# Transformer layer stack: state-space mixer, grouped attention, neighbourhood attention, squared-ReLU MLP

A Trainium2 kernel in raw Bass, and a series of changes to it. Each change is traced through the code, then its result is given.

The kernel walks a list of weight units from `plan()`; each unit is a 128 by 2048 weight tile brought by DMA into one of three `raw` slots and split into a high part `whi` on the scalar engine and a low part `wlo` on the vector engine. `b_half` multiplies the tile with activations that are also held in halves (`A1h`/`A1l` or `A2h`/`A2l`), accumulating in a main PSUM bank, and the evacuation adds the result to the residual `XR` or feeds a generator that `step` advances as the units go by. A `Turner` normalises `XR` by chunks of 512 columns, transposes each chunk through the side PSUM banks, applies the gains and refills `A1h` and `A1l`. Five queues, one per engine, are built in program order; `put` returns a semaphore count for an entry that signals, and an entry waits for exactly the counts it was handed. Lists such as `main_free`, `side_free` and `xr_tok` carry those counts from the last user of a buffer to the next.

## The inputs

The reference program's inputs, by name, type and shape:

~~~text
x: float32 [1, 256, 2048]
positions: int32 [1, 256]
ln_g: float32 [2, 2048]
ln_b: float32 [2, 2048]
a_w_in: float32 [1, 2048, 10304]
a_conv_w: float32 [1, 4, 6144]
a_conv_b: float32 [1, 6144]
a_dt_bias: float32 [1, 64]
a_log: float32 [1, 64]
a_d: float32 [1, 64]
a_norm_w: float32 [1, 4096]
a_w_out: float32 [1, 4096, 2048]
kv_w: float32 [2048, 512]
kv_b: float32 [512]
b_w_in: float32 [1, 2048, 4096]
b_q_bias: float32 [1, 2048]
b_sinks: float32 [1, 32]
b_w_out: float32 [1, 2048, 2048]
norm_mix_2: float32 [1, 2048]
norm_mlp_2: float32 [1, 2048]
na_w_qkv_2: float32 [1, 2048, 6144]
na_q_gain_2: float32 [1, 128]
na_k_gain_2: float32 [1, 128]
na_rel_bias_2: float32 [1, 16, 15, 31]
na_w_o_2: float32 [1, 2048, 2048]
ml_w_up_2: float32 [0, 2048, 8192]
ml_conv_w_2: float32 [0, 4, 4096]
ml_conv_b_2: float32 [0, 4096]
ml_w_q_2: float32 [0, 1024, 4, 4]
ml_w_k_2: float32 [0, 1024, 4, 4]
ml_w_v_2: float32 [0, 1024, 4, 4]
ml_w_ig_2: float32 [0, 12288, 8]
ml_b_ig_2: float32 [0, 8]
ml_w_fg_2: float32 [0, 12288, 8]
ml_b_fg_2: float32 [0, 8]
ml_out_norm_2: float32 [0, 4096]
ml_skip_2: float32 [0, 4096]
ml_w_down_2: float32 [0, 4096, 2048]
mlp_w1_2: float32 [1, 2048, 8192]
mlp_w2_2: float32 [1, 8192, 2048]
~~~

## The kernel

This version passes the check below. Parts that the changes do not touch are left out, as marked.

~~~python
from contextlib import ExitStack
import numpy as np
import concourse.bass as bass
from concourse import mybir
P = 128
D = 2048
T = 256
NT = T // P
KT = D // P
ND = D // 512
D_INNER = 4096
NH_S = 64
NG = 8
HG = NH_S // NG
CONV_DIM = 6144
DT_COL = D_INNER + CONV_DIM
X_COL = D_INNER
B_COL = 2 * D_INNER
C_COL = 2 * D_INNER + NG * P
KVH = 4
QPK = 8
NAH = 16
GRID_W = 64
WIN_H = 8
WIN_W = 16
HID = 8192
QT = 4
ALPHA = float(np.float32(4.0 ** 0.25))
EPS = 1e-5
RMS_EPS = 1e-6
NEG = -1e30
NA_SCALE = float(np.float32(P ** -0.5))
QUANT = 12288.0
ALU = mybir.AluOpType
ACT = mybir.ActivationFunctionType
AX_X = mybir.AxisListType.X
# ... lines 37 to 40 left out
C_NORMW = 96
C_CONV = C_NORMW + 32
C_DTB = C_CONV + 48 * 5
C_ALOG = C_DTB + 1
C_QG = C_ALOG + 1
C_KG = C_QG + 1
C_SINK = C_KG + 1
C_DSK = C_SINK + 32
NCOL = C_DSK + NH_S
K_ID, K_TRI, K_ATT, K_FREQ = 0, 128, 512, 896
NCON = 904
def plan():
    u = []
    def b(tag, w, col):
        return [("B", tag + (i,), w, 4 * i, col) for i in range(4)]
    def out_proj(g):
        return [("B", ("ao", g, nb), "a_w_out", 4 * g, nb * 512) for nb in range(ND)]
    for g in range(NG):
        if g == 0:
            z = b(("z", g), "a_w_in", 0)
            u += z[:3] + [("A", ("dt",), "a_w_in", DT_COL)] + z[3:]
        u.append(("A", ("B", g), "a_w_in", B_COL + g * P))
        u.append(("A", ("C", g), "a_w_in", C_COL + g * P))
        u += [("A", ("x", g, i), "a_w_in", X_COL + g * 512 + i * P) for i in range(4)]
        if g:
            u += b(("z", g), "a_w_in", g * 512)
            u += out_proj(g - 1)
    u += out_proj(NG - 1)
    u += b(("kv", 0), "kv_w", 0)
    gates = [("A", ("g", j, i), "b_w_in", D + j * 512 + i * P) for j in range(KVH) for i in range(4)]
    for j, n in enumerate((2, 2, 4, 8)):
        u += b(("q", j), "b_w_in", j * 512) + gates[:n]
        gates = gates[n:]
    for nb in range(ND):
        u += b(("bo", nb), "b_w_out", nb * 512)
    for kind, j in (("nv", 0), ("nk", 0), ("nq", 0), ("nv", 1), ("nk", 1), ("nq", 1), ("nv", 2), ("nk", 2),
                    ("nq", 2), ("nk", 3), ("nq", 3), ("nv", 3)):
        u += b((kind, j), "na_w_qkv_2", {"nq": 0, "nk": D, "nv": 2 * D}[kind] + j * 512)
    for nb in range(ND):
        u += b(("no", nb), "na_w_o_2", nb * 512)
    for s in range(QT):
        first = 4 if s == 0 else 0
        if first:
            u += b(("upb",), "mlp_w1_2", 0)
        u += [("A", ("up", s, i), "mlp_w1_2", (16 * s + i) * P) for i in range(first, 16)]
        u += [("B", ("down", s, nb, i), "mlp_w2_2", 16 * s + 4 * i, nb * 512) for nb in range(ND) for i in range(4)]
    return u
# ... lines 88 to 95 left out
class Lines:
    def __init__(self, nc, ctx):
        self.nc, self.ctx = nc, ctx
        self.q = {e: [] for e in ("sync", "act", "dve", "pe", "pool")}
        self.n = {}
    def sem(self, name):
        s = self.ctx.enter_context(self.nc.semaphore(name))
        self.n[name] = 0
        return (name, s)
    def put(self, eng, fn, after, sem=None, by=1):
        waits = {}
        for w in after:
            for name, s, v in (w if isinstance(w, list) else [w]):
                if v > waits.get(name, (s, 0))[1]:
                    waits[name] = (s, v)
        self.q[eng].append((fn, waits, sem, by))
        if sem is None:
            return []
        self.n[sem[0]] += by
        return [(sem[0], sem[1], self.n[sem[0]])]
    def run(self, eng, e):
        seen = {}
        for fn, waits, sem, by in self.q[eng]:
            for name, (s, v) in waits.items():
                if seen.get(name, 0) < v:
                    e.wait_ge(s, v)
                    seen[name] = v
            r = fn(e)
            if sem is not None:
                r.then_inc(sem[1], by)
def stack_kernel(nc, wst, xT, xtok, pos, cols, rows, nabias, consts, out, dbg=None, upto=None):
    units = plan()
    if upto is not None:
        units = units[:upto]
    NU = len(units)
    scratch = nc.dram_tensor("cum_scratch", [NH_S, T], F32, kind="Internal").ap()
    with ExitStack() as ctx:
        L = Lines(nc, ctx)
        def sb(name, shape, dt=F32):
            return ctx.enter_context(nc.sbuf_tensor(name, shape, dt))
        s_raw = [L.sem(f"s_raw{i}") for i in range(3)]
        s_hi, s_lo, s_mm = L.sem("s_hi"), L.sem("s_lo"), L.sem("s_mm")
        s_act, s_dve, s_pe, s_pool = L.sem("s_act"), L.sem("s_dve"), L.sem("s_pe"), L.sem("s_pool")
        s_out = L.sem("s_out")
        raw = sb("raw", [P, 3, 2048])
        whi = sb("whi", [P, 3, 2048], F32R)
        wlo = sb("wlo", [P, 3, 2048], F32R)
        A1h = sb("A1h", [P, KT, T], F32R)
        A1l = sb("A1l", [P, KT, T], F32R)
        A2h = sb("A2h", [P, KT, T], F32R)
        A2l = sb("A2l", [P, KT, T], F32R)
        XR = sb("XR", [P, NT, D])
        CO = sb("CO", [P, NCOL])
        KO = sb("KO", [P, NCON])
        SM = sb("SM", [P, 512])
        W = sb("W", [P, 11904])
        bank = [ctx.enter_context(nc.psum_tensor(f"bank{i}", [P, 512], F32)) for i in range(8)]
        def A(fn, *after):
            return L.put("act", fn, after, s_act)
        def V(fn, *after):
            return L.put("dve", fn, after, s_dve)
        def G(fn, *after):
            return L.put("pool", fn, after, s_pool)
        def M(fn, *after, sig=False):
            return L.put("pe", fn, after, s_pe if sig else None)
        def load_dma(dst, src, sem, *after):
            return L.put("sync", lambda e: e.dma_start(dst, src), after, sem, 16)
        def dma(dst, src, name, *after):
            return load_dma(dst, src, L.sem(name), *after)
        def act(out_, in_, func, *after, **kw):
            return A(lambda e: e.activation(out_, in_, func, **kw), *after)
        def tt(out_, a, b, op, *after):
            return V(lambda e: e.tensor_tensor(out_, a, b, op), *after)
        def ts(out_, a, s1, s2, op0, op1, *after):
            if s2 is None:
                return V(lambda e: e.tensor_scalar(out_, a, s1, None, op0), *after)
            return V(lambda e: e.tensor_scalar(out_, a, s1, s2, op0, op1), *after)
        def stt(out_, a, s, b, op0, op1, *after):
            return V(lambda e: e.scalar_tensor_tensor(out=out_, in0=a, scalar=s, in1=b, op0=op0, op1=op1), *after)
        def ttr(out_, a, b, scale, init, op0, op1, acc, *after):
            return V(lambda e: e.tensor_tensor_reduce(out=out_, in0=a, in1=b, scale=scale, scalar=init,
                                                      op0=op0, op1=op1, accum_out=acc), *after)
        def vcopy(out_, in_, *after):
            return V(lambda e: e.tensor_copy(out_, in_), *after)
        def transpose(out_, in_, *after, sig=False, n=P):
            return M(lambda e: e.transpose(out_, in_, KO[0:n, K_ID:K_ID + n]), *after, sig=sig)
        def mm(out_, lhsT, rhs, start, stop, *after, sig=False):
            return M(lambda e: e.matmul(out_, lhsT, rhs, start=start, stop=stop), *after, sig=sig)
        def rsqrt(dst, src, n, *after):
            return G(lambda e: e.tensor_tensor(dst, src, SM[:, S_MH:S_MH + n], ALU.pow), *after)
        S_MH = 0
        S_COS = 8
        S_SIN = 40
        S_BN = 72
        S_MV = 120
        S_RS = 124
        S_NB = 126
        S_R2 = 128
        S_SS = 130
        S_A = 132
        S_G2N, S_B2N = 160, 176
        S_T = 192
        N_SUM2 = 248 + 4
        main_free = [[], [], [], []]
        side = [bank[4 + i] for i in range(4)]
        side_free = [[] for _ in range(4)]
        nxt_bank = [0]
        nxt_side = [0]
        def side_bank():
            nxt_side[0] += 1
            return nxt_side[0] % 4
        def main_bank():
            b = nxt_bank[0] % 4
            nxt_bank[0] += 1
            return b
        k = V(lambda e: e.memset(W[:, 4096:4096 + 384], 0.0))
        for _ in range(5):
            mm(side[3][:, 0:T], W[:, 4096:4096 + P], W[:, 4096 + P:4096 + P + T], True, True, k)
        raw_tok, hi_tok, lo_tok, mm_tok, w_tok = {}, {}, {}, {}, {}
        def load(u):
            if u < NU:
                raw_tok[u] = load_dma(raw[:, u % 3, :], wst[u], s_raw[u % 3],
                                      *([hi_tok[u - 3], lo_tok[u - 3]] if u >= 3 else []))
        def hi(u):
            if u < NU and u not in hi_tok:
                s = u % 3
                hi_tok[u] = L.put("act", lambda e: e.activation(whi[:, s, :], raw[:, s, :], ACT.Copy),
                                  [raw_tok[u], mm_tok[u - 3]], s_hi)
        def lo(u):
            if u < NU and u not in lo_tok:
                s = u % 3
                lo_tok[u] = L.put("dve", lambda e: e.tensor_tensor(wlo[:, s, :], raw[:, s, :], whi[:, s, :],
                                                                   ALU.subtract),
                                  [raw_tok[u], hi_tok[u], mm_tok[u - 3]], s_lo)
                w_tok[u] = [hi_tok[u] + lo_tok[u]] * 4
        t_mh = V(lambda e: e.memset(SM[:, S_MH:S_MH + 8], -0.5))
        a1_tok = [[[], []] for _ in range(KT)]
        a2_tok = [[[], []] for _ in range(KT)]
        s_x0 = [L.sem(f"s_x0_{k}") for k in range(4)]
        s_w = [[L.sem(f"s_w{u}_{k}") for k in range(4)] for u in range(4)]
        xs_tok, w_piece = [], {}
        def load_piece(u, k):
            w_piece[u, k] = load_dma(raw[:, u % 3, k * 512:(k + 1) * 512], wst[u][:, k * 512:(k + 1) * 512], s_w[u][k],
                                     *([hi_tok[u - 3], lo_tok[u - 3]] if u >= 3 else []))
        def split_piece(u, k, high=True, low=True):
            w_in, wh, wl = (b[:, u % 3, k * 512:(k + 1) * 512] for b in (raw, whi, wlo))
            if high:
# ... lines 243 to 248 left out
        def load_x(c):
            xc_tok[c] = dma(W[:, c * 1024:(c + 1) * 1024], xT[:, c * 1024:(c + 1) * 1024], f"s_ld_x{c}")
# ... lines 251 to 294 left out
        def signalled(fn, after=()):
            return L.put("pe", fn, after, s_mm)
# ... lines 297 to 309 left out
        def b_half(u, t, b, ah, al, kt0, toks, first, last, ks=range(4)):
            s = u % 3
            o = bank[b][:, :]
            for k in ks:
                h, low = ah[:, kt0 + k, t * P:(t + 1) * P], al[:, kt0 + k, t * P:(t + 1) * P]
                wh, wl = whi[:, s, k * 512:(k + 1) * 512], wlo[:, s, k * 512:(k + 1) * 512]
                w = [w_tok[u][k], toks[kt0 + k][t]]
                if k == 0 and first:
                    w.append(main_free[b])
                mm(o, h, wh, first and k == 0, False, *w)
                mm(o, low, wh, False, False)
                if k < 3:
                    mm(o, h, wl, False, False)
                else:
                    done = signalled(lambda e, o=o, h=h, wl=wl: e.matmul(o, h, wl, start=False, stop=last))
                    if t == 1:
                        mm_tok[u] = done
                    return done
        def add_to_residual(nb, t, b, done, scale=1.0, factor=None):
            x = XR[:, t, nb * 512:(nb + 1) * 512]
            if factor is not None:
                k = stt(x, bank[b][:, :], factor[:, t:t + 1], x, ALU.mult, ALU.add, done, xr_tok[t][nb], r3_tok[0])
            elif scale == 1.0:
                k = tt(x, bank[b][:, :], x, ALU.add, done, xr_tok[t][nb])
            else:
                k = stt(x, x, scale, bank[b][:, :], ALU.mult, ALU.add, done, xr_tok[t][nb])
            main_free[b] = k
            xr_tok[t][nb] = k
        bn_tok = [[None] * ND for _ in range(NT)]
        def bn_piece(nb, t):
            bn_tok[t][nb] = V(lambda e: e.bn_stats(out=SM[:, S_BN + t * 24 + nb * 6:S_BN + t * 24 + nb * 6 + 6],
                                                   in_=XR[:, t, nb * 512:(nb + 1) * 512]), xr_tok[t][nb])
        ss_tok = [[None] * ND for _ in range(NT)]
        def square_piece(nb, t, junk, *after):
            ss_tok[t][nb] = act(junk, XR[:, t, nb * 512:(nb + 1) * 512], ACT.Square, xr_tok[t][nb], *after,
                                accum_out=SM[:, S_A + 4 * t + nb:S_A + 4 * t + nb + 1])
        def rms_rstd(t, dst, eps):
            k = V(lambda e: e.tensor_reduce(SM[:, S_SS + t:S_SS + t + 1], SM[:, S_A + 4 * t:S_A + 4 * t + 4],
                                            axis=AX_X, op=ALU.add), *ss_tok[t])
            k = ts(SM[:, S_SS + t:S_SS + t + 1], SM[:, S_SS + t:S_SS + t + 1], 1.0 / D, eps, ALU.mult, ALU.add, k)
            return rsqrt(SM[:, dst + t:dst + t + 1], SM[:, S_SS + t:S_SS + t + 1], 1, k, t_mh)
        tr_tok = [None] * ND
        class Turner:
            def __init__(self, norm, src, g, b, wtmp, *after):
                self.norm_piece, self.src, self.g, self.b, self.after = norm, src, g, b, after
                self.tmp = [W[:, wtmp + i * 512:wtmp + (i + 1) * 512] for i in range(2)]
                self.free = [[], []]
                self.n_tok = {}
            def norm(self, n):
                if n < 2 * ND:
                    self.n_tok[n] = self.norm_piece(n // 2, n % 2)
            def turn(self, n):
                c, t = n // 2, n % 2
                tmp = self.tmp[t]
                self.e = []
                for pr in range(2):
                    b = (2 * n + pr) % 4
                    for i in range(2):
                        f = (2 * pr + i) * P
                        pt = transpose(side[b][:, i * P:(i + 1) * P], self.src(t, c)[:, f:f + P], self.n_tok[n],
                                       side_free[b], t_ko, sig=True)
                    for i in range(2):
                        k = 4 * c + 2 * pr + i
                        o, x = tmp[:, (2 * pr + i) * P:(2 * pr + i + 1) * P], side[b][:, i * P:(i + 1) * P]
                        e = self.affine(o, x, k, pr == 1, pt, self.free[t])
                    side_free[b] = e
                    self.e += e
                tr_tok[c] = pt
            def affine(self, o, x, k, on_act, *after):
                g, b = self.g[:, k:k + 1], self.b[:, k:k + 1] if self.b is not None else None
                if on_act:
                    return act(o, x, ACT.Identity, *after, *self.after, scale=g, bias=0.0 if b is None else b)
                if b is None:
                    return ts(o, x, g, None, ALU.mult, ALU.bypass, *after, *self.after)
                return ts(o, x, g, b, ALU.mult, ALU.add, *after, *self.after)
            def halve(self, n):
                c, t = n // 2, n % 2
                tmp = self.tmp[t].rearrange("p (k c) -> p k c", k=4)
                h, low = A1h[:, 4 * c:4 * c + 4, t * P:(t + 1) * P], A1l[:, 4 * c:4 * c + 4, t * P:(t + 1) * P]
                th = act(h, tmp, ACT.Copy, self.e)
                tl = tt(low, tmp, h, ALU.subtract, th, self.e)
                self.free[t] = tl
                for k in range(4 * c, 4 * c + 4):
                    a1_tok[k][t] = th + tl
            def norms(self, c):
                for t in range(NT):
                    self.norm(2 * c + t)
            def quarter(self, c):
                if c >= ND:
                    return
                for pr in range(2):
                    n = 2 * c + pr
                    bk = side[n % 4]
                    for i in range(2):
                        for t in range(NT):
                            pt = transpose(bk[:, i * T + t * P:i * T + (t + 1) * P],
                                           self.src(t, c)[:, (2 * pr + i) * P:(2 * pr + i + 1) * P],
                                           self.n_tok[2 * c + t], side_free[n % 4], sig=True)
                    for i in range(2):
                        k = 4 * c + 2 * pr + i
                        e = self.affine(self.tmp[pr][:, i * T:(i + 1) * T], bk[:, i * T:(i + 1) * T], k,
                                        pr == 1 or c == 1, pt, self.free[pr])
                    side_free[n % 4] = e
                    k = 4 * c + 2 * pr
                    tmp = self.tmp[pr].rearrange("p (k c) -> p k c", k=2)
                    th = act(A1h[:, k:k + 2, :], tmp, ACT.Copy, e)
                    tl = tt(A1l[:, k:k + 2, :], tmp, A1h[:, k:k + 2, :], ALU.subtract, th, e)
                    self.free[pr] = tl
                    a1_tok[k] = a1_tok[k + 1] = [th + tl] * 2
                tr_tok[c] = pt
        def ln_stats(t):
            k = V(lambda e: e.bn_aggr(out=SM[:, S_MV + 2 * t:S_MV + 2 * t + 2],
                                      in_=SM[:, S_BN + 24 * t:S_BN + 24 * t + 24]), *bn_tok[t])
            k = ts(SM[:, S_RS + t:S_RS + t + 1], SM[:, S_MV + 2 * t + 1:S_MV + 2 * t + 2], EPS, None,
                   ALU.add, ALU.bypass, k)
            stat_tok[t] = rsqrt(SM[:, S_RS + t:S_RS + t + 1], SM[:, S_RS + t:S_RS + t + 1], 1, k, t_mh)
        def ln_chunk(c, t):
            x = XR[:, t, c * 512:(c + 1) * 512]
            if t == 1 or c == 0:
                k = ts(x, x, SM[:, S_MV + 2 * t:S_MV + 2 * t + 1], SM[:, S_RS + t:S_RS + t + 1],
                       ALU.subtract, ALU.mult, stat_tok[t], xr_tok[t][c])
            else:
                if c == 1:
                    mean_tok[0] = stt(SM[:, S_NB + t:S_NB + t + 1], SM[:, S_MV + 2 * t:S_MV + 2 * t + 1], -1.0,
                                      SM[:, S_RS + t:S_RS + t + 1], ALU.mult, ALU.mult, stat_tok[t])
                k = act(x, x, ACT.Identity, stat_tok[t], mean_tok[0], xr_tok[t][c],
                        scale=SM[:, S_RS + t:S_RS + t + 1], bias=SM[:, S_NB + t:S_NB + t + 1])
            xr_tok[t][c] = k
            return k
        stat_tok = [None, None]
        mean_tok = [None]
        def layernorm(g, b, wtmp, *after):
            return Turner(ln_chunk, lambda t, c: XR[:, t, c * 512:(c + 1) * 512], g, b, wtmp, *after)
        def affine_residual(layer, wrow, wjunk, *after):
            srow = [L.sem(f"s_row{layer}_{i}") for i in range(2)]
            junk_free = []
            ld = {}
            def rowload(c, *free):
                i = c % 2
                for n in range(2):
# ... lines 450 to 477 left out
        W_CUM, W_E = 0, 2048
        W_XDT, W_XD, W_ZS, W_Y = 5120, 6144, 7168, 8192
        W_CBM, W_XF = 9216, 9600
        W_DTS = 11136
# ... lines 482 to 501 left out
                def post():
                    xf_tok[slot] = act(xf[slot], xf[slot], ACT.Silu, k)
                return post
            return late
        def dt_stage(banks, done):
# ... lines 507 to 551 left out
            side_free[1] = k
            dts_tok.append(k)
        def per_head(ap):
            return ap.unsqueeze(2).broadcast_to([P, HG, 64])
        def cum_load(g):
            if g < NG:
                cum_tok[g] = dma(W[:, W_CUM:W_CUM + 2048],
                                 scratch.rearrange("h t -> (h t)").unsqueeze(0)[:, g * 2048:(g + 1) * 2048]
                                 .partition_broadcast(P), f"s_cum{g}", cum_dram[0], cum_free[0], x_staged)
        cum_tok = {}
        cum_free = [[]]
        def ssd(g):
            cum = W[:, W_CUM:W_CUM + 2048]
            E = W[:, W_E:W_E + 3072]
            dif = {}
            late = {0: 2, 1: 2}.get(g, 0)
            plan_dif = {0: {6: (0, 1), 7: (2, 3), 8: (4, 5), 9: (6, 7)}, 1: {6: (0, 1, 2), 7: (3, 4, 5), 8: (6, 7)}}.get(
                g, {1: (0,), 2: (1,), 3: (2,), 4: (3,), 5: (4, 5), 6: (6, 7)})
            def differences(heads):
                for h in heads:
                    c = W_DTS + 256 + g * HG + h
                    act(E[:, h * 384:h * 384 + T], cum[:, h * T:(h + 1) * T], ACT.Relu,
                        cum_tok[g], dts_tok[0], m_free[0], scale=-1.0, bias=W[:, c:c + 1])
                    dif[h] = act(E[:, h * 384 + T:(h + 1) * 384], cum[:, h * T + P:(h + 1) * T], ACT.Relu,
                                 scale=-1.0, bias=W[:, c + 64:c + 65])
                    cum_free[0] = dif[h]
            def decays(hh):
                e4 = E[:, hh * 1536:(hh + 1) * 1536]
                return act(e4, e4, ACT.Exp, dif[4 * hh + 3], scale=-1.0)
            def masked(hh, e):
                m = E[:, hh * 1536:(hh + 1) * 1536].rearrange("p (h c) -> p h c", h=4)
                return tt(m, m, mask_t.unsqueeze(1).broadcast_to([P, 4, 384]), ALU.mult, e, kcb)
            def heads_out(hh, m):
# ... lines 585 to 591 left out
                return k
            def by_head(ap):
                return ap.rearrange("p (h c) -> p h c", h=HG)
            y = [W[:, W_Y + t * 512:W_Y + (t + 1) * 512] for t in range(NT)]
# ... lines 596 to 710 left out
        SMR = sb("SMR", [P, 16], F32R)
# ... lines 712 to 723 left out
        W_KT, W_V, W_QTK, W_QT, W_O, W_GS = 0, 1024, 1536, 2560, 3584, 4608
        W_S, W_QB, W_KVB = 6656, 10880, 11392
        W_KD = 9728
# ... lines 727 to 741 left out
            def f(b, done):
                k_in = bank[b][:, 0:256].rearrange("p (h c) -> p h c", h=KVH)
                v_in = bank[b][:, 256:512].rearrange("p (h c) -> p h c", h=KVH)
                kb = W[:, W_KVB:W_KVB + 256].rearrange("p (h c) -> p h c", h=KVH)
                vb = W[:, W_KVB + 256:W_KVB + 512].rearrange("p (h c) -> p h c", h=KVH)
                att["kd"][t] = tt(kd[:, t, :, 0, :], k_in, kb, ALU.add, done, att["kvb"])
                att["v"][t] = tt(vk[:, t, :, :], v_in, vb, ALU.add, done)
                main_free[b] = att["v"][t]
                if t == 1:
                    spawn("kT", k_turn())
# ... lines 752 to 765 left out
            def f(b, done):
                att["q"][t] = tt(qtk[:, t, :], bank[b][:, :], W[:, W_QB:W_QB + 512], ALU.add, done, att["qb"],
                                 att["q_free"])
                main_free[b] = att["q"][t]
                if t == 1:
                    if j + 1 < KVH:
                        att["qb"] = load_dma(W[:, W_QB:W_QB + 512],
                                             rows[4:5, (j + 1) * 512:(j + 2) * 512].partition_broadcast(P), s_qb,
                                             att["q"][0], att["q"][1])
                    spawn(f"att{j}", attention(j))
            return f
        S_M, S_SUM, S_ESK = 200, 216, 232
        def attention(j):
# ... lines 779 to 790 left out
            S = W[:, W_S:W_S + 3072].rearrange("p (h c) -> p h c", h=QPK)
            cuts = ((0, P), (P, 384))
            mt, neg, e, pv = {}, {}, {}, {}
            def scores(hh):
# ... lines 795 to 811 left out
                att["qT_free"] = ps
            def two(col, r):
                return SM[:, col:col + 16].rearrange("p (c h) -> p c h", c=2)[:, :, 2 * r:2 * r + 2]
            def exps(r):
# ... lines 816 to 837 left out
            def turn(r):
                for h in (2 * r, 2 * r + 1):
                    bk = side_bank()
                    for i in range(3):
                        pt = transpose(side[bk][:, i * P:(i + 1) * P], S[:, h, i * P:(i + 1) * P], e[h],
                                       side_free[bk], sig=True)
                    if h % 2:
                        k = vcopy(S[:, h, :], side[bk][:, 0:384], pt)
                    else:
                        k = act(S[:, h, :], side[bk][:, 0:384], ACT.Copy, pt)
                    pv[h] = side_free[bk] = k
            def values(r):
                bk = side_bank()
                two = ((2 * r, 0), (2 * r + 1, 64))
                w = [pv[2 * r], pv[2 * r + 1], att["v"][0], att["v"][1], side_free[bk]]
                for h, c in two:
                    mm(side[bk][c:c + 64, 0:T], vk[:, 0, j, :], S[:, h, 0:T], True, False, *w)
                for h, c in two:
                    po = mm(side[bk][c:c + 64, P:T], vk[:, 1, j, :], S[:, h, T:384], False, True, sig=True)
                att["S_free"][2 * r] = att["S_free"][2 * r + 1] = po
                side_free[bk] = att["o"][j, r] = act(oT[:, r, :], side[bk][:, 0:T], ACT.Copy, po, att["o_free"][r // 2])
# ... lines 859 to 899 left out
        N_V, N_K, N_Q, N_KT, N_QT, N_S, N_PT, N_B, N_J = 0, 2048, 3072, 4096, 5120, 6144, 8192, 9216, 11264
# ... lines 901 to 909 left out
        N_SS, N_RR, N_M, N_SUM = 200, 216, 232, 240
# ... lines 911 to 925 left out
            def f(b, done):
                dst, free = {"nv": (nv[j % 2], na["v_free"][j % 2]), "nk": (nk, na["k_free"]),
                             "nq": (nq, na["q_free"])}[kind]
                k = act(dst[:, t, :], bank[b][:, :], ACT.Copy, done, free)
                main_free[b] = k
                if kind == "nv":
                    na["v"][j % 2][t] = k
                else:
                    na[kind[1]][t] = k
                if kind == "nk" and t == 1:
                    spawn(f"nk{j}", side_norm(0, j))
                if kind == "nq" and t == 1:
                    spawn(f"na{j}", neighbour(j))
# ... lines 939 to 980 left out
        def neighbour(j):
# ... lines 982 to 984 left out
            S = [W[:, N_S + i * 512:N_S + (i + 1) * 512] for i in range(4)]
            PT = [W[:, N_PT + i * 512:N_PT + (i + 1) * 512] for i in range(2)]
# ... lines 987 to 1026 left out
            def turn(h):
                bk = side_bank()
                for kb in range(NT):
                    for t in range(NT):
                        pt = transpose(side[bk][:, kb * T + t * P:kb * T + (t + 1) * P],
                                       S[h][:, t * T + kb * P:t * T + (kb + 1) * P], ex[h], side_free[bk], sig=True)
                na["S_free"][h] = pt
                ks = []
                for kb in range(NT):
                    dst, src = PT[h % 2][:, kb * T:(kb + 1) * T], side[bk][:, kb * T:(kb + 1) * T]
                    r = SM[:, S_R2 + kb:S_R2 + kb + 1]
                    if h % 2 == 0:
                        ks.append(act(dst, src, ACT.Identity, pt, na["PT_free"][h % 2], scale=r))
                    else:
                        ks.append(ts(dst, src, r, None, ALU.mult, ALU.bypass, pt, na["PT_free"][h % 2]))
                side_free[bk] = ks[1]
                tr[h] = ks[0] + ks[1]
            def values(h):
                bk = side_bank()
                v = nv[j % 2]
                for kb in range(NT):
                    po = mm(side[bk][:, 0:T], v[:, kb, h * P:(h + 1) * P], PT[h % 2][:, kb * T:(kb + 1) * T],
                            kb == 0, kb == 1, tr[h], na["v"][j % 2][0], na["v"][j % 2][1], side_free[bk], sig=kb == 1)
                na["PT_free"][h % 2] = po
                kt = 4 * j + h
                th = act(A2h[:, kt, :], side[bk][:, 0:T], ACT.Copy, po)
                tl = tt(A2l[:, kt, :], side[bk][:, 0:T], A2h[:, kt, :], ALU.subtract, th)
                side_free[bk] = tl
                a2_tok[kt] = [th + tl] * 2
                return po
# ... lines 1057 to 1064 left out
            yield
            turn(0), turn(1)
            normalised(2), normalised(3)
            yield
            values(0), values(1)
            turn(2), turn(3)
            yield
            values(2)
            na["v_free"][j % 2] = values(3)
        M_TMP, M_R, M_H, M_HB = 2048, 4096, 5120, 6144
        r_free = [[] for _ in range(4)]
        h_free = [[] for _ in range(4)]
        r3_tok = [None]
        def mlp_operand(c):
            if c == 0:
                x3_turner[0] = Turner(lambda c, t: xr_tok[t][c], lambda t, c: XR[:, t, c * 512:(c + 1) * 512],
                                      CO[:, C_NMLP:C_NMLP + 16], None, M_TMP)
            x3_turner[0].norms(c)
            x3_turner[0].quarter(c)
            yield
            for t in range(NT):
                square_piece(c, t, W[:, N_J:N_J + 512], ss_last[0])
                ss_last[0] = ss_tok[t][c]
            if c == ND - 1:
                yield
                k = [rms_rstd(t, S_R2, RMS_EPS) for t in range(NT)]
                yield
                r3_tok[0] = tt(SM[:, S_R2SQ:S_R2SQ + 2], SM[:, S_R2:S_R2 + 2], SM[:, S_R2:S_R2 + 2], ALU.mult, *k)
        x3_turner, ss_last = [None], [[]]
        def upb_evac(t):
            hb = W[:, M_HB + t * 512:M_HB + (t + 1) * 512]
            def f(b, done):
                k = act(hb, bank[b][:, :], ACT.Relu, done)
                main_free[b] = k
                k = tt(hb, hb, hb, ALU.mult, k)
                def turned():
                    yield
                    for i in range(4):
                        pt = transpose(side[t][:, i * P:(i + 1) * P], hb[:, i * P:(i + 1) * P], k, side_free[t], sig=True)
                    ps = side[t][:, :].rearrange("p (k c) -> p k c", k=4)
                    h, low = A2h[:, 0:4, t * P:(t + 1) * P], A2l[:, 0:4, t * P:(t + 1) * P]
                    th = act(h, ps, ACT.Copy, pt)
                    tl = tt(low, ps, h, ALU.subtract, th)
                    side_free[t] = tl
                    for i in range(4):
                        a2_tok[i][t] = th + tl
                spawn(f"upb{t}", turned())
            return f
        def up_evac(i):
            def late(banks, done):
                r = W[:, M_R + (i % 4) * T:M_R + (i % 4 + 1) * T]
                hh = W[:, M_H + (i % 4) * T:M_H + (i % 4 + 1) * T]
                k = act(r, bank[banks[0]][:, 0:T], ACT.Relu, done[0], r_free[i % 4])
                main_free[banks[0]] = k
                k = tt(hh, r, r, ALU.mult, k, h_free[i % 4])
                r_free[i % 4] = k
                def post():
                    th = act(A2h[:, i, :], hh, ACT.Copy, k)
                    tl = tt(A2l[:, i, :], hh, A2h[:, i, :], ALU.subtract, th)
                    h_free[i % 4] = tl
                    a2_tok[i] = [th + tl] * 2
                return post
            return late
        return_taps = []
        def tap(name, ap, *after):
            if dbg and name in dbg:
                return_taps.append(dma(dbg[name], ap, "s_dbg_" + name, *after))
        gens = {}
        def spawn(name, gen):
            gens[name] = gen
        def step(only=None):
            for n in list(gens) if only is None else [n for n in only if n in gens]:
                try:
                    next(gens[n])
                except StopIteration:
                    del gens[n]
        def drain(name):
            if name in gens:
                for _ in gens.pop(name):
                    pass
        def handlers(tag):
            kind = tag[0]
            if kind == "dt":
                def late(banks, done):
                    spawn("dt", dt_stage(banks, done))
                    next(gens["dt"])
                return dict(acts="a1", late=late)
# ... lines 1152 to 1161 left out
            if kind == "z":
                def ev(t):
                    def f(b, done):
                        zs_tok[t] = act(zs[:, t, :], bank[b][:, :], ACT.Silu, done, zs_free[t], x_staged)
                        main_free[b] = zs_tok[t]
                    return f
                return dict(acts="a1", ev=ev, n=4)
            if kind == "ao":
                g, nb = tag[1], tag[2]
                def ev(t):
                    def f(b, done):
                        add_to_residual(nb, t, b, done, ALPHA if g == 0 else 1.0)
                        if nb == ND - 1 and t == 1:
                            a2_free[g % 2] = done
                        return stats_post(nb, t, "ln") if g == NG - 1 else None
                    return f
# ... lines 1178 to 1193 left out
            if kind in ("bo", "no"):
                nb, i = tag[1], tag[2]
                def ev(t):
                    def f(b, done):
                        add_to_residual(nb, t, b, done, ALPHA if kind == "bo" else 1.0)
                        return stats_post(nb, t, "ln" if kind == "bo" else "rms")
                    return f
# ... lines 1201 to 1204 left out
            if kind in ("nv", "nk", "nq"):
                j = tag[1]
                h = dict(acts="a1", ev=lambda t: na_evac(kind, j, t), n=4)
                if tag == ("nv", 0, 0):
                    def pre():
                        k1 = tt(SM[:, S_G2N:S_G2N + 16], CO[:, C_LNG1:C_LNG1 + 16], CO[:, C_NMIX:C_NMIX + 16],
                                ALU.mult, t_co)
                        k2 = tt(SM[:, S_B2N:S_B2N + 16], CO[:, C_LNB1:C_LNB1 + 16], CO[:, C_NMIX:C_NMIX + 16],
                                ALU.mult, t_co)
                        return layernorm(SM[:, S_G2N:S_G2N + 16], SM[:, S_B2N:S_B2N + 16], N_PT, k1, k2)
                    h["pre"] = pre
                if tag == ("nv", 0, 1):
                    h["start"] = start_neighbour
                if tag == ("nv", 0, 3):
                    def aff():
                        yield from affine_residual(1, N_S, N_J, tr_tok[ND - 1])
                        yield from rms_of_x2()
                    h["start"] = lambda: spawn("r2", aff())
                return h
            if kind == "upb":
                return dict(acts="a1", ev=upb_evac, n=4)
            if kind == "up":
                return dict(acts="a1", late=up_evac(tag[2]))
            if kind == "down":
                sq, nb = tag[1], tag[2]
                def ev(t):
                    def f(b, done):
                        add_to_residual(nb, t, b, done, factor=SM[:, S_R2SQ:S_R2SQ + 2])
                        if sq == QT - 1:
                            load_dma(out[t][:, nb * 512:(nb + 1) * 512], XR[:, t, nb * 512:(nb + 1) * 512], s_out,
                                     xr_tok[t][nb])
                    return f
                return dict(acts="a2", ev=ev, n=4)
            raise AssertionError(tag)
        def stats_post(nb, t, which):
            class Post:
                def __call__(self):
                    if which == "ln":
                        bn_piece(nb, t)
                    elif t == 1:
                        spawn(f"x3_{nb}", mlp_operand(nb))
                def more(self):
                    if nb == ND - 1:
                        ln_stats(t)
            return Post()
        pending = []
        turner = None
        nblk = []
        for u in range(NU):
            kind, tag = units[u][0], units[u][1]
            h = handlers(tag)
            nxt = handlers(units[u + 1][1]) if u + 1 < NU else {}
            a, toks = ((A1h, A1l), a1_tok) if h["acts"] == "a1" else ((A2h, A2l), a2_tok)
            posts = [f() for f in pending]
            pending = []
            if "pre" in h:
                turner.turn(0)
                for p in posts:
                    p()
                    p.more()
                turner.halve(0)
                turner.norm(2)
                hi(u + 2)
                turner.norm(1)
                turner.norm(3)
                nblk = [main_bank(), main_bank()]
                b_half(u, 0, nblk[0], *a, 0, toks, True, False, ks=(0,))
                turner.turn(1)
                b_half(u, 0, nblk[0], *a, 0, toks, True, False, ks=(1, 2, 3))
                turner.halve(1)
                lo(u + 1)
                turner.quarter(1)
                turner.norms(2)
                b_half(u, 1, nblk[1], *a, 0, toks, True, False)
                lo(u + 2)
                load(u + 4)
                load(u + 5)
                step()
                continue
            if u == 1:
                for k in range(4):
                    split_piece(3, k)
            hi(u + 2)
            if "pre" not in nxt and not (turner and tag[-1] < 3):
                lo(u + 2)
            if u == 6:
                load_residual()
            for p in posts:
                if p:
                    p()
            for n in h.get("before", ()):
                drain(n)
            if "start" in h:
# ... lines 1298 to 1302 left out
            else:
# ... lines 1304 to 1313 left out
                else:
# ... lines 1315 to 1324 left out
                    elif tag[0] == "no" and tag[1] == 0:
                        step([f"na{KVH - 1}"])
                    elif turner:
                        turner.quarter(i + 1)
                        turner.norms(i + 2)
                        lo(u + 2)
                    done1 = b_half(u, 1, nblk[1], *a, kt0, toks, first, last)
                    if last:
                        pending.append(lambda h=h, b=nblk[1], done=done1: h["ev"](1)(b, done))
                        if "pre" not in nxt:
                            turner = None
            if "pre" not in nxt and u:
                load(u + 5)
            step()
        for f in pending:
            p = f()
            if p:
                p()
        for n in list(gens):
            drain(n)
        tap("xr", XR[:, :, :], *[xr_tok[t][nb] for t in range(NT) for nb in range(ND)])
        tap("a2h", A2h[:, :, :].bitcast(F32), *[x for k in a2_tok for x in k])
        tap("a2l", A2l[:, :, :].bitcast(F32), *[x for k in a2_tok for x in k])
        if L.n["s_out"]:
            return_taps.append([(s_out[0], s_out[1], L.n["s_out"])])
        for n in return_taps:
            L.put("sync", lambda e: e.nop(), [n])
        blk = ctx.enter_context(nc.Block())
        @blk.sync
        def _(e):
            L.run("sync", e)
        @blk.scalar
        def _(e):
            L.run("act", e)
        @blk.vector
        def _(e):
            L.run("dve", e)
        @blk.gpsimd
        def _(e):
            L.run("pool", e)
        @blk.tensor
        def _(e):
            L.run("pe", e)
def layout(i):
    def f(a):
        return np.asarray(a)
# ... lines 1371 to 1388 left out
    def fcols(v):
        return v.reshape(-1, P).T
# ... lines 1391 to 1430 left out
def kernel(**inputs):
# ... lines 1432 to 1436 left out
    args = [nc.dram_tensor(k, a.shape, _mybir.dt.from_np(a.dtype), kind="ExternalInput").ap()
            for k, a in arrays.items()]
    out = nc.dram_tensor("out", (NT, P, D), _mybir.dt.float32, kind="ExternalOutput").ap()
# ... lines 1440 to 1443 left out
~~~

## The check

Each version is built for the chip and then run in the instruction-level simulator with its race detector on. The run must end, and the outputs must be finite and agree with the reference within bounds. A version can fail by a data race (a PSUM bank conflict among them), a semaphore race, a deadlock, NaN or inf, wrong values, a read of memory that it has not written, or a refusal by the build. The simulator fills memory that was never written with NaN and refuses most reads of bytes that still belong to an earlier tile.

## Change 1, to the kernel above

~~~diff
--- before.py
+++ after.py
@@ -397,26 +397,34 @@
             def quarter(self, c):
                 if c >= ND:
                     return
+                pt = []
+                for i in range(4):
+                    n = (2 * c + i % 2) % 4
+                    for t in range(NT):
+                        tr_tok[c] = transpose(side[n][:, (i // 2) * T + t * P:(i // 2) * T + (t + 1) * P],
+                                              self.src(t, c)[:, i * P:(i + 1) * P],
+                                              self.n_tok[2 * c + t], side_free[n] if i < 2 else [], sig=True)
+                    pt.append(tr_tok[c])
+                e = [None] * 4
+                for i in range(4):
+                    n, half, pr = (2 * c + i % 2) % 4, i // 2, i // 2
+                    e[i] = self.affine(self.tmp[pr][:, (i % 2) * T:(i % 2 + 1) * T],
+                                       side[n][:, half * T:(half + 1) * T], 4 * c + i, i % 2 == 1 or c == 1,
+                                       pt[i], self.free[pr])
+                    if i == 3:
+                        side_free[(2 * c) % 4], side_free[(2 * c + 1) % 4] = e[2], e[3]
+                    if i == 1 or i == 3:
+                        k = 4 * c + 2 * pr
+                        two = self.tmp[pr].rearrange("p (k c) -> p k c", k=2)
+                        th = act(A1h[:, k:k + 2, :], two, ACT.Copy, e[i - 1], e[i])
+                        a1_tok[k] = a1_tok[k + 1] = [th] * 2
                 for pr in range(2):
-                    n = 2 * c + pr
-                    bk = side[n % 4]
-                    for i in range(2):
-                        for t in range(NT):
-                            pt = transpose(bk[:, i * T + t * P:i * T + (t + 1) * P],
-                                           self.src(t, c)[:, (2 * pr + i) * P:(2 * pr + i + 1) * P],
-                                           self.n_tok[2 * c + t], side_free[n % 4], sig=True)
-                    for i in range(2):
-                        k = 4 * c + 2 * pr + i
-                        e = self.affine(self.tmp[pr][:, i * T:(i + 1) * T], bk[:, i * T:(i + 1) * T], k,
-                                        pr == 1 or c == 1, pt, self.free[pr])
-                    side_free[n % 4] = e
                     k = 4 * c + 2 * pr
-                    tmp = self.tmp[pr].rearrange("p (k c) -> p k c", k=2)
-                    th = act(A1h[:, k:k + 2, :], tmp, ACT.Copy, e)
-                    tl = tt(A1l[:, k:k + 2, :], tmp, A1h[:, k:k + 2, :], ALU.subtract, th, e)
+                    two = self.tmp[pr].rearrange("p (k c) -> p k c", k=2)
+                    th = a1_tok[k][0]
+                    tl = tt(A1l[:, k:k + 2, :], two, A1h[:, k:k + 2, :], ALU.subtract, th, e[2 * pr], e[2 * pr + 1])
                     self.free[pr] = tl
                     a1_tok[k] = a1_tok[k + 1] = [th + tl] * 2
-                tr_tok[c] = pt
         def ln_stats(t):
             k = V(lambda e: e.bn_aggr(out=SM[:, S_MV + 2 * t:S_MV + 2 * t + 2],
                                       in_=SM[:, S_BN + 24 * t:S_BN + 24 * t + 24]), *bn_tok[t])
@@ -1259,12 +1267,13 @@
             pending = []
             if "pre" in h:
                 turner.turn(0)
+                for _ in range(5):
+                    mm(side[3][:, 0:T], KO[:, 0:P], KO[:, 0:T], True, True, side_free[3])
                 for p in posts:
                     p()
                     p.more()
                 turner.halve(0)
                 turner.norm(2)
-                hi(u + 2)
                 turner.norm(1)
                 turner.norm(3)
                 nblk = [main_bank(), main_bank()]
@@ -1274,6 +1283,7 @@
                 turner.halve(1)
                 lo(u + 1)
                 turner.quarter(1)
+                hi(u + 2)
                 turner.norms(2)
                 b_half(u, 1, nblk[1], *a, 0, toks, True, False)
                 lo(u + 2)
~~~

The change makes `quarter` issue all its transposes first, alternating between two side banks, regroups the affines and subtractions, adds five filler matmuls and moves `hi(u + 2)` later. Two things are to be checked: whether no `affine` reads a `side` bank while a transpose is still writing its other half, and whether the filler matmuls into `side[3]` overwrite nothing still to be read.

In the new `quarter`, block `i` goes to bank `(2 * c + i % 2) % 4`, half `i // 2`, and the loop issues blocks 0, 1, 2, 3 with two transposes each. For `c` = 1, block 0 fills columns 0 to 255 of `side[2]`, and block 2 fills columns 256 to 511 of the same bank.

The first `affine` waits for `pt[0]`, the second of eight transposes. Block 2 is the fifth and sixth, and that affine is handed no token for them. With `c == 1` it is an activation, so the scalar engine may read `side[2]` while the tensor engine still writes it. The Trainium skill's page on PSUM states that two engines on one bank and quadrant collide even on disjoint columns, and that the hardware does not arbitrate.

The fillers wait for `side_free[3]`. `turn(0)` used `side[0]` and `side[1]`, and the transposes of `turn(1)` refill columns 0 to 255 of `side[3]` from behind them on the same queue. They destroy nothing; the unordered bank access in `quarter(1)` is what breaks.

Verdict: it fails with a data race.

Result: the version failed with a data race.

~~~text
PsumBankConflict: PSUM bank conflict (core 0): Activation READ(bank6) and the earlier PE WRITE(bank6) both use PSUM bank 6, partitions 0-31, and nothing orders them: the earlier instruction is PE instruction #4266 and engine Activation is only synchronized with PE instructions through #4262. Two engines may not access one 2048-byte PSUM bank within the same 32-partition quadrant at the same time, reads included and whether or not their bytes overlap (here partitions 0-127 on PE and 0-127 on Activation): the bank is one single-ported RAM per partition and the hardware does not arbitrate. On trn2 the NEFF runs to completion and NRT reports TRAINIUM_NC_ERROR_TYPE_PSUM_COLLISION (NRT_EXEC_COMPLETED_WITH_ERR, code 1004), a colliding read can return corrupted data and a colliding Activation or DVE write is mostly dropped; measured for every pairing of a PE write, an Activation read or write and a DVE read or write in one block, clean across quadrants and across banks. Order the two with a semaphore wait, or put them on different banks. (neuron-cc's scheduler fences such pairs, in a pass concourse does not run; Tile serializes the accesses to each PSUM bank.)
[cut]
~~~

## Change 2, to the kernel above

This one passes the check and is taken as given; a later change starts from it.

~~~diff
--- before.py
+++ after.py
@@ -565,7 +565,7 @@
             E = W[:, W_E:W_E + 3072]
             dif = {}
             late = {0: 2, 1: 2}.get(g, 0)
-            plan_dif = {0: {6: (0, 1), 7: (2, 3), 8: (4, 5), 9: (6, 7)}, 1: {6: (0, 1, 2), 7: (3, 4, 5), 8: (6, 7)}}.get(
+            plan_dif = {0: {6: (0, 1), 7: (2, 3), 8: (4, 5), 9: (6, 7)}, 1: {7: (0, 1, 2), 8: (3, 4, 5), 9: (6, 7)}}.get(
                 g, {1: (0,), 2: (1,), 3: (2,), 4: (3,), 5: (4, 5), 6: (6, 7)})
             def differences(heads):
                 for h in heads:
~~~

## Change 3, to the kernel above

~~~diff
--- before.py
+++ after.py
@@ -397,26 +397,34 @@
             def quarter(self, c):
                 if c >= ND:
                     return
+                pt = {}
+                for i in (0, 2, 1, 3):
+                    n = (2 * c + i % 2) % 4
+                    for t in range(NT):
+                        tr_tok[c] = transpose(side[n][:, (i // 2) * T + t * P:(i // 2) * T + (t + 1) * P],
+                                              self.src(t, c)[:, i * P:(i + 1) * P],
+                                              self.n_tok[2 * c + t], side_free[n] if i < 2 else [], sig=True)
+                    pt[i % 2] = tr_tok[c]
+                e = [None] * 4
+                for i in range(4):
+                    n, half, pr = (2 * c + i % 2) % 4, i // 2, i // 2
+                    e[i] = self.affine(self.tmp[pr][:, (i % 2) * T:(i % 2 + 1) * T],
+                                       side[n][:, half * T:(half + 1) * T], 4 * c + i, i % 2 == 1 or c == 1,
+                                       pt[i % 2], self.free[pr])
+                    if i == 3:
+                        side_free[(2 * c) % 4], side_free[(2 * c + 1) % 4] = e[2], e[3]
+                    if i == 1 or i == 3:
+                        k = 4 * c + 2 * pr
+                        two = self.tmp[pr].rearrange("p (k c) -> p k c", k=2)
+                        th = act(A1h[:, k:k + 2, :], two, ACT.Copy, e[i - 1], e[i])
+                        a1_tok[k] = a1_tok[k + 1] = [th] * 2
                 for pr in range(2):
-                    n = 2 * c + pr
-                    bk = side[n % 4]
-                    for i in range(2):
-                        for t in range(NT):
-                            pt = transpose(bk[:, i * T + t * P:i * T + (t + 1) * P],
-                                           self.src(t, c)[:, (2 * pr + i) * P:(2 * pr + i + 1) * P],
-                                           self.n_tok[2 * c + t], side_free[n % 4], sig=True)
-                    for i in range(2):
-                        k = 4 * c + 2 * pr + i
-                        e = self.affine(self.tmp[pr][:, i * T:(i + 1) * T], bk[:, i * T:(i + 1) * T], k,
-                                        pr == 1 or c == 1, pt, self.free[pr])
-                    side_free[n % 4] = e
                     k = 4 * c + 2 * pr
-                    tmp = self.tmp[pr].rearrange("p (k c) -> p k c", k=2)
-                    th = act(A1h[:, k:k + 2, :], tmp, ACT.Copy, e)
-                    tl = tt(A1l[:, k:k + 2, :], tmp, A1h[:, k:k + 2, :], ALU.subtract, th, e)
+                    two = self.tmp[pr].rearrange("p (k c) -> p k c", k=2)
+                    th = a1_tok[k][0]
+                    tl = tt(A1l[:, k:k + 2, :], two, A1h[:, k:k + 2, :], ALU.subtract, th, e[2 * pr], e[2 * pr + 1])
                     self.free[pr] = tl
                     a1_tok[k] = a1_tok[k + 1] = [th + tl] * 2
-                tr_tok[c] = pt
         def ln_stats(t):
             k = V(lambda e: e.bn_aggr(out=SM[:, S_MV + 2 * t:S_MV + 2 * t + 2],
                                       in_=SM[:, S_BN + 24 * t:S_BN + 24 * t + 24]), *bn_tok[t])
@@ -1259,12 +1267,13 @@
             pending = []
             if "pre" in h:
                 turner.turn(0)
+                for _ in range(5):
+                    mm(side[3][:, 0:T], KO[:, 0:P], KO[:, 0:T], True, True, side_free[3])
                 for p in posts:
                     p()
                     p.more()
                 turner.halve(0)
                 turner.norm(2)
-                hi(u + 2)
                 turner.norm(1)
                 turner.norm(3)
                 nblk = [main_bank(), main_bank()]
@@ -1274,6 +1283,7 @@
                 turner.halve(1)
                 lo(u + 1)
                 turner.quarter(1)
+                hi(u + 2)
                 turner.norms(2)
                 b_half(u, 1, nblk[1], *a, 0, toks, True, False)
                 lo(u + 2)
~~~

The change makes `quarter` transpose all four blocks first, one side bank after the other, regroups its affines and subtractions, adds five filler matmuls and moves `hi(u + 2)` later. Two things are to be checked: whether `pt[i % 2]` covers every transpose into the bank an `affine` reads, and whether `side_free` and `self.free` cover all reads of each bank and `tmp` half before reuse.

The transposes are issued as `(0, 2, 1, 3)`: blocks 0 and 2, four transposes, fill both halves of `side[(2 * c) % 4]`, then blocks 1 and 3 fill the next bank. Each later block overwrites `pt[i % 2]`, so `pt[0]` is the last transpose of block 2 and `pt[1]` that of block 3. By the Trainium skill's page on PSUM, the tensor engine's writes land in issue order, so an `affine` starts after all four writes to its bank.

Affines 0 and 2 read one bank on one engine, scalar when `c == 1` and vector otherwise; affines 1 and 3 are always scalar. Those queues are strict FIFO, so `e[2]` and `e[3]` in `side_free` cover both reads of each bank. For `tmp[pr]`, the `ACT.Copy` waits for both affines, the `tt` waits for the copy and both affines, and that `tt` becomes `self.free[pr]`.

The fillers wait for `side_free[3]`, `turn(0)` having used sides 0 and 1. `hi(u + 2)` still precedes `lo(u + 2)` and `load(u + 5)`, which need its token.

Verdict: it passes the check.

Result: the version passed the check.

## Change 4, on top of change 2

~~~diff
--- before.py
+++ after.py
@@ -325,11 +325,9 @@
                     if t == 1:
                         mm_tok[u] = done
                     return done
-        def add_to_residual(nb, t, b, done, scale=1.0, factor=None):
+        def add_to_residual(nb, t, b, done, scale=1.0):
             x = XR[:, t, nb * 512:(nb + 1) * 512]
-            if factor is not None:
-                k = stt(x, bank[b][:, :], factor[:, t:t + 1], x, ALU.mult, ALU.add, done, xr_tok[t][nb], r3_tok[0])
-            elif scale == 1.0:
+            if scale == 1.0:
                 k = tt(x, bank[b][:, :], x, ALU.add, done, xr_tok[t][nb])
             else:
                 k = stt(x, x, scale, bank[b][:, :], ALU.mult, ALU.add, done, xr_tok[t][nb])
@@ -1071,26 +1069,19 @@
             yield
             values(2)
             na["v_free"][j % 2] = values(3)
-        M_TMP, M_R, M_H, M_HB = 2048, 4096, 5120, 6144
+        M_XN, M_TMP, M_R, M_H, M_HB = 0, 2048, 4096, 5120, 6144
         r_free = [[] for _ in range(4)]
         h_free = [[] for _ in range(4)]
-        r3_tok = [None]
-        def mlp_operand(c):
-            if c == 0:
-                x3_turner[0] = Turner(lambda c, t: xr_tok[t][c], lambda t, c: XR[:, t, c * 512:(c + 1) * 512],
-                                      CO[:, C_NMLP:C_NMLP + 16], None, M_TMP)
-            x3_turner[0].norms(c)
-            x3_turner[0].quarter(c)
-            yield
-            for t in range(NT):
-                square_piece(c, t, W[:, N_J:N_J + 512], ss_last[0])
-                ss_last[0] = ss_tok[t][c]
-            if c == ND - 1:
-                yield
-                k = [rms_rstd(t, S_R2, RMS_EPS) for t in range(NT)]
-                yield
-                r3_tok[0] = tt(SM[:, S_R2SQ:S_R2SQ + 2], SM[:, S_R2:S_R2 + 2], SM[:, S_R2:S_R2 + 2], ALU.mult, *k)
-        x3_turner, ss_last = [None], [[]]
+        def xn(t, c):
+            i = c % 2
+            return W[:, M_XN + (2 * i + t) * 512:M_XN + (2 * i + t + 1) * 512]
+        def rms_chunk(c, t):
+            x = XR[:, t, c * 512:(c + 1) * 512]
+            r = SM[:, S_R2 + t:S_R2 + t + 1]
+            free = tr_tok[c - 2] if c >= 2 else []
+            if t == 1 or c == 0:
+                return ts(xn(t, c), x, r, None, ALU.mult, ALU.bypass, stat_tok[t], xr_tok[t][c], free)
+            return act(xn(t, c), x, ACT.Identity, stat_tok[t], xr_tok[t][c], free, scale=r)
         def upb_evac(t):
             hb = W[:, M_HB + t * 512:M_HB + (t + 1) * 512]
             def f(b, done):
@@ -1229,23 +1220,34 @@
                 sq, nb = tag[1], tag[2]
                 def ev(t):
                     def f(b, done):
-                        add_to_residual(nb, t, b, done, factor=SM[:, S_R2SQ:S_R2SQ + 2])
+                        add_to_residual(nb, t, b, done)
                         if sq == QT - 1:
                             load_dma(out[t][:, nb * 512:(nb + 1) * 512], XR[:, t, nb * 512:(nb + 1) * 512], s_out,
                                      xr_tok[t][nb])
                     return f
                 return dict(acts="a2", ev=ev, n=4)
             raise AssertionError(tag)
+        junk_last = [[]]
         def stats_post(nb, t, which):
             class Post:
                 def __call__(self):
                     if which == "ln":
                         bn_piece(nb, t)
-                    elif t == 1:
-                        spawn(f"x3_{nb}", mlp_operand(nb))
+                    elif nb == ND - 1:
+                        x = XR[:, t, nb * 512:(nb + 1) * 512]
+                        c = S_A + 4 * t + nb
+                        ss_tok[t][nb] = ttr(W[:, N_J:N_J + 512], x, x, 1.0, 0.0, ALU.mult, ALU.add,
+                                            SM[:, c:c + 1], xr_tok[t][nb], junk_last[0])
+                        junk_last[0] = ss_tok[t][nb]
+                    else:
+                        square_piece(nb, t, W[:, N_J:N_J + 512], junk_last[0])
+                        junk_last[0] = ss_tok[t][nb]
                 def more(self):
                     if nb == ND - 1:
-                        ln_stats(t)
+                        if which == "ln":
+                            ln_stats(t)
+                        else:
+                            stat_tok[t] = rms_rstd(t, S_R2, RMS_EPS)
             return Post()
         pending = []
         turner = None
~~~

The change replaces `mlp_operand` and the squared-RMS factor on the down projection with `rms_chunk`, which scales `XR` into `xn` staging, and statistics taken in `stats_post`. Two things are to be checked: whether a `Turner` over `rms_chunk` fills `A1h` and `A1l` before the `upb` units read them, and whether `Post.more` runs for the "rms" case so that `stat_tok` follows `rms_rstd`.

The diff defines `rms_chunk` and `xn` and holds no use of either as a norm or source of a `Turner`. Both names are new, so unchanged lines cannot call them. The `upb` handler stays `return dict(acts="a1", ev=upb_evac, n=4)`, so `"pre" in h` is false and no turner is made. In the version it starts from, `mlp_operand` refilled `A1h` and `A1l` through `x3_turner[0].quarter(c)`; that function is deleted. `a1_tok` keeps finished tokens from the layer norm built for `("nv", 0, 0)`, so the `upb` and `up` matmuls multiply `mlp_w1_2` with the neighbourhood attention's operand: ordered and finite, but of the wrong tensor.

The unit after the last `no` unit is `("upb", 0)`, whose branch runs `p()` without `p.more()`. For `t` = 1 `rms_rstd` is therefore not called by that post. The down projection has also lost `factor=SM[:, S_R2SQ:S_R2SQ + 2]`, so the RMS of the current residual enters neither before nor after the MLP.

The waits of the `upb` and `up` matmuls on `a1_tok` are met by old tokens, so they raise no race; the output disagrees with the reference.

Verdict: it gives wrong values.

Result: the version gave wrong values.

~~~text
output 0 (1, 256, 2048): relative error 1.071e+00 (under 2e-2 is asked for); farthest at (0, 155, 1178): -176.89366149902344 for 365.5701599121094
~~~

## Change 5, on top of change 3

~~~diff
--- before.py
+++ after.py
@@ -123,10 +123,8 @@
             r = fn(e)
             if sem is not None:
                 r.then_inc(sem[1], by)
-def stack_kernel(nc, wst, xT, xtok, pos, cols, rows, nabias, consts, out, dbg=None, upto=None):
+def stack_kernel(nc, wst, xT, xtok, pos, cols, rows, nabias, consts, out):
     units = plan()
-    if upto is not None:
-        units = units[:upto]
     NU = len(units)
     scratch = nc.dram_tensor("cum_scratch", [NH_S, T], F32, kind="Internal").ap()
     with ExitStack() as ctx:
@@ -433,11 +431,11 @@
             stat_tok[t] = rsqrt(SM[:, S_RS + t:S_RS + t + 1], SM[:, S_RS + t:S_RS + t + 1], 1, k, t_mh)
         def ln_chunk(c, t):
             x = XR[:, t, c * 512:(c + 1) * 512]
-            if t == 1 or c == 0:
+            if t == 1 or c < 2:
                 k = ts(x, x, SM[:, S_MV + 2 * t:S_MV + 2 * t + 1], SM[:, S_RS + t:S_RS + t + 1],
                        ALU.subtract, ALU.mult, stat_tok[t], xr_tok[t][c])
             else:
-                if c == 1:
+                if c == 2:
                     mean_tok[0] = stt(SM[:, S_NB + t:S_NB + t + 1], SM[:, S_MV + 2 * t:S_MV + 2 * t + 1], -1.0,
                                       SM[:, S_RS + t:S_RS + t + 1], ALU.mult, ALU.mult, stat_tok[t])
                 k = act(x, x, ACT.Identity, stat_tok[t], mean_tok[0], xr_tok[t][c],
@@ -1133,10 +1131,6 @@
                     a2_tok[i] = [th + tl] * 2
                 return post
             return late
-        return_taps = []
-        def tap(name, ap, *after):
-            if dbg and name in dbg:
-                return_taps.append(dma(dbg[name], ap, "s_dbg_" + name, *after))
         gens = {}
         def spawn(name, gen):
             gens[name] = gen
@@ -1273,17 +1267,17 @@
                     p()
                     p.more()
                 turner.halve(0)
-                turner.norm(2)
+                hi(u + 2)
                 turner.norm(1)
                 turner.norm(3)
                 nblk = [main_bank(), main_bank()]
                 b_half(u, 0, nblk[0], *a, 0, toks, True, False, ks=(0,))
                 turner.turn(1)
+                turner.norm(2)
                 b_half(u, 0, nblk[0], *a, 0, toks, True, False, ks=(1, 2, 3))
                 turner.halve(1)
                 lo(u + 1)
                 turner.quarter(1)
-                hi(u + 2)
                 turner.norms(2)
                 b_half(u, 1, nblk[1], *a, 0, toks, True, False)
                 lo(u + 2)
@@ -1352,13 +1346,7 @@
                 p()
         for n in list(gens):
             drain(n)
-        tap("xr", XR[:, :, :], *[xr_tok[t][nb] for t in range(NT) for nb in range(ND)])
-        tap("a2h", A2h[:, :, :].bitcast(F32), *[x for k in a2_tok for x in k])
-        tap("a2l", A2l[:, :, :].bitcast(F32), *[x for k in a2_tok for x in k])
-        if L.n["s_out"]:
-            return_taps.append([(s_out[0], s_out[1], L.n["s_out"])])
-        for n in return_taps:
-            L.put("sync", lambda e: e.nop(), [n])
+        L.put("sync", lambda e: e.nop(), [[(s_out[0], s_out[1], L.n["s_out"])]])
         blk = ctx.enter_context(nc.Block())
         @blk.sync
         def _(e):
~~~

The change removes the debug taps and `upto`, moves `turner.norm(2)` after `turner.turn(1)` and `hi(u + 2)` before it, and normalises chunk 1 of both token tiles on the vector engine. Two things are to be checked: whether `n_tok[2]` is set before `quarter(1)` without a circular wait among the queues, and whether `S_NB` is written before every activation that takes it as bias.

In the "pre" branch `norm(2)` now follows `turn(1)` and precedes `quarter(1)`, so `n_tok[2]` exists when the transposes look it up. With `c < 2` it is a `ts` on the vector queue, behind the two `ts` of `turn(1)`. Those wait for transposes that need `n_tok[1]` and stand behind `b_half` with `ks=(0,)`, which needs `halve(0)`; all were queued earlier. `hi(u + 2)` waits for `raw_tok[u + 2]` and `mm_tok[u - 1]`, also earlier entries. Each wait names an earlier `put`, so no circle closes.

`S_NB` is written by the `stt` under `c == 2` with `t` = 0, reached by `norms(2)`. The activations of chunks 2 and 3 wait for `mean_tok[0]`; chunks 0 and 1 take `ts` and do not read `S_NB`. Before the next layer norm rewrites it, the vector queue has passed the `tt` of `quarter(3)`, which waits for a scalar copy queued after the chunk 3 activation.

`dbg` and `upto` default to `None`, and the final `nop` waits for the whole count of `s_out`, 8 stores of 16, or 128.

Verdict: it passes the check.

Result: the version passed the check.
